# A change to a kernel

A Trainium2 kernel in raw Bass for eight cores. Each change is traced through the code before it is run; then its result is given, and at the end why.

## The inputs

From the reference program:

~~~python
D_MODEL = 2048
BATCH = 4
SEQ = 2048
DEPTH = 1
GRID_W = 64
CTX_LEN = 256
HEAD_DIM = 128
N_Q_HEADS = 12
N_KV_HEADS = 4
Q_PER_KV = N_Q_HEADS // N_KV_HEADS
N_FOURIER_GROUPS = 4
FOURIER_GROUP_DIM = 128
ATTN_WIDTH = N_Q_HEADS * HEAD_DIM
KV_WIDTH = N_KV_HEADS * HEAD_DIM
FOURIER_WIDTH = N_FOURIER_GROUPS * FOURIER_GROUP_DIM
IN_WIDTH = ATTN_WIDTH + 2 * KV_WIDTH + FOURIER_WIDTH
MIX_WIDTH = ATTN_WIDTH + FOURIER_WIDTH
D_FF = 4 * D_MODEL
Q_BLOCK = 128
ROPE_THETA = 10000.0
ROPE_AXIS_DIM = HEAD_DIM // 2
N_MOD = 6
EPS = 1e-6
kernel_name = "hybrid_gqa_fourier_dit_prefix_layer"
def setup_inputs(seed: int = 0) -> dict:
    key = jax.random.key(seed)
    ks = jax.random.split(key, 16)
    f32 = jnp.float32
    n = lambda k, shape, s: jax.random.normal(k, shape, f32) * s
    return {
        "x": n(ks[0], (BATCH, SEQ, D_MODEL), 1.0),
        "c": n(ks[1], (BATCH, D_MODEL), 1.0),
        "ctx": n(ks[2], (BATCH, CTX_LEN, D_MODEL), 1.0),
        "c_ctx": n(ks[3], (D_MODEL,), 1.0),
        "w_ada": n(ks[4], (DEPTH, D_MODEL, N_MOD * D_MODEL), D_MODEL ** -0.5),
        "b_ada": n(ks[5], (DEPTH, N_MOD * D_MODEL), 0.02),
        "norm1_g": 1.0 + n(ks[6], (DEPTH, D_MODEL), 0.02),
        "w_in": n(ks[7], (DEPTH, D_MODEL, IN_WIDTH), D_MODEL ** -0.5),
        "q_norm_g": 1.0 + n(ks[8], (DEPTH, HEAD_DIM), 0.02),
        "k_norm_g": 1.0 + n(ks[9], (DEPTH, HEAD_DIM), 0.02),
        "w_fourier": n(ks[10], (DEPTH, N_FOURIER_GROUPS, FOURIER_GROUP_DIM, FOURIER_GROUP_DIM), FOURIER_GROUP_DIM ** -0.5),
        "w_out": n(ks[11], (DEPTH, MIX_WIDTH, D_MODEL), MIX_WIDTH ** -0.5),
        "norm2_g": 1.0 + n(ks[12], (DEPTH, D_MODEL), 0.02),
        "w_mlp1": n(ks[13], (DEPTH, D_MODEL, D_FF), D_MODEL ** -0.5),
        "w_mlp2": n(ks[14], (DEPTH, D_FF, D_MODEL), D_FF ** -0.5),
        "final_norm_g": 1.0 + n(ks[15], (D_MODEL,), 0.02),
    }
~~~

## The kernel

This version passes the check below. Parts that the changes do not touch are left out, as marked.

~~~python
import numpy as np
from contextlib import ExitStack
import concourse.bass as bass
import concourse.mybir as mybir
from concourse.bass_utils import run_bass_kernel_spmd
F32 = mybir.dt.float32
BF16 = mybir.dt.bfloat16
ALU = mybir.AluOpType
AF = mybir.ActivationFunctionType
AX = mybir.AxisListType
D = 2048
SEQ = 2048
BATCH = 4
CTX = 256
NOWN = 1024
# ... lines 16 to 21 left out
KB = 1024
# ... lines 23 to 25 left out
NT = 18
# ... lines 27 to 30 left out
NQK = 42
QKU = [(t, 3) for t in range(NT)] + [(t, cb) for cb in range(3) for t in range(8)]
ADAORD = (2, 3, 5)
# ... lines 34 to 105 left out
def build_program():
    nc = bass.Bass("TRN2", target_bir_lowering=False)
    def din(name, shape, dt=F32):
        return nc.dram_tensor(name, list(shape), dt, kind="ExternalInput").ap()
# ... lines 110 to 117 left out
    g2col_d = din("g2col", [128, 16])
    w_in = din("w_in", [D, 3072])
    qkg_d = din("qkg", [128, 4, 128])
    wf_d = din("w_f", [4, 128, 128])
    w_out = din("w_out", [D, D])
    w1 = din("w1", [D, DFF])
    w2 = din("w2", [DFF, D])
    fg_d = din("fg_bc", [128, D])
    ident_d = din("ident", [128, 128])
    sel8_d = din("sel8", [128, 8])
    selr_d = din("selr", [128, 4, 128])
# ... lines 129 to 135 stand in the diff
    with ExitStack() as st:
        arena = st.enter_context(nc.sbuf_tensor("arena", [128, ARENA_BYTES // 4], F32))
        psum = st.enter_context(nc.psum_tensor("psum", [128, 4096], F32))
        def AV(off, nbytes, dt=F32):
            off, nbytes = int(off), int(nbytes)
            assert off % 4 == 0 and nbytes % 4 == 0 and off + nbytes <= ARENA_BYTES, (off, nbytes)
            a = arena[:, off // 4:(off + nbytes) // 4]
            if dt == BF16:
                a = a.bitcast(BF16)
            return a
        def PS(bank):
            return psum[:, bank * 512:(bank + 1) * 512]
        def PSB(bank):
            return psum[:, bank * 512:(bank + 1) * 512].bitcast(BF16)
        o = 0
        ident = AV(o, 256, BF16); o += 256
# ... lines 152 to 158 left out
        modcol = AV(o, 768).rearrange("p (m j r) -> p m j r", m=6, j=16); o += 768
        gs = AV(o, 192).rearrange("p (k j) -> p k j", k=3); o += 192
        stat = AV(o, 1408); o += 1408
        fcol = AV(o, 72); o += 72
        dcol = AV(o, 64); o += 64
        assert o <= 6.5 * KB
        base = 6.5 * KB
        WB = [AV(base, 16 * KB, BF16).rearrange("p (k n) -> p k n", k=16), AV(base + 16 * KB, 16 * KB, BF16).rearrange("p (k n) -> p k n", k=16)]
# ... lines 167 to 170 left out
        P0 = V0 + 18.5 * KB
        H0 = P0 + 16 * KB
        T0 = H0 + 72 * KB
# ... lines 174 to 176 left out
        PQ = AV(P0, 8 * KB, BF16).rearrange("p (v c n) -> p v c n", v=2, c=4)
        hT = AV(H0, 72 * KB, BF16).rearrange("p (t k n) -> p t k n", t=NT, k=16)
        XT = [AV(QT0 + i * 8 * KB, 8 * KB) for i in range(4)]
        XN = [AV(o_, 4 * KB, BF16) for o_ in (QT0 + 32 * KB, QT0 + 36 * KB, P0, P0 + 4 * KB)]
        JUNK1 = AV(T0 + 16 * KB, 4 * KB, BF16)
        MODROW1 = AV(QT0 + 40 * KB, 2 * KB)
        VT = [AV(QT0 + ((i + 4) % 8) * 4 * KB, 4 * KB, BF16).rearrange("p (k n) -> p k n", k=16) for i in range(8)]
# ... lines 184 to 197 stand in the diff
        SQ = AV(T0, 2 * KB)
        RA = [AV(T0 + 2 * KB + i * 2 * KB, 2 * KB) for i in range(2)]
        RB = [AV(T0 + 6 * KB + i * 2 * KB, 2 * KB) for i in range(2)]
        XB = [AV(T0 + 10 * KB + i * KB, KB, BF16) for i in range(3)]
        ROPE = [AV(T0 + 13 * KB + i * KB, KB).rearrange("p (a n) -> p a n", a=2) for i in range(7)]
        mixT = AV(H0, 32 * KB, BF16).rearrange("p (k n) -> p k n", k=16)
        FT = AV(H0 + 32 * KB, 16 * KB, BF16).rearrange("p (c a n) -> p c a n", c=4, a=2)
        PT = [AV(H0 + 48 * KB + i * 1536, 1536, BF16).rearrange("p (c n) -> p c n", c=2) for i in range(4)]
        ON = [AV(H0 + 54 * KB + i * 768, 768, BF16) for i in range(2)]
        ABT = [AV(H0 + 56 * KB + i * 2 * KB, 2 * KB, BF16).rearrange("p (a n) -> p a n", a=2) for i in range(2)]
        wcs = AV(H0 + 60 * KB, 2 * KB, BF16).rearrange("p (g d) -> p g d", g=8)
        cc_t = AV(H0 + 62 * KB, 512)
        sc_t = AV(H0 + 62 * KB + 512, 512)
# ... lines 211 to 217 stand in the diff
        WOF = AV(H0 + 32 * KB, 16 * KB, BF16).rearrange("p (k n) -> p k n", k=16)
        GT1 = AV(T0 + 4 * KB, 8 * KB)
        GT2 = AV(T0 + 12 * KB, 8 * KB)
        TMPE = [AV(E0 + i * 2 * KB, 2 * KB) for i in range(4)]
        JUNK2 = AV(T0, 4 * KB, BF16)
        XN2 = [AV(o_, 4 * KB, BF16) for o_ in (H0 + 48 * KB, H0 + 52 * KB, H0 + 60 * KB, E0 + 8 * KB)]
        h2T = mixT
        W2S0 = AV(H0 + 32 * KB, 16 * KB, BF16).rearrange("p (a n) -> p a n", a=4)
        W2S1 = AV(E0, 12 * KB, BF16).rearrange("p (a n) -> p a n", a=3)
        W2C = [[W2S0[:, j, :] for j in range(4)], [W2S1[:, j, :] for j in range(3)] + [AV(T0, 4 * KB, BF16)]]
        A2T = [AV(o_, 8 * KB, BF16).rearrange("p (j n) -> p j n", j=4) for o_ in (H0 + 64 * KB, T0 + 4 * KB)]
# ... lines 229 to 239 left out
        def sem(name):
            return st.enter_context(nc.semaphore(name))
        l_cc, l_cst, l_ident, l_qkg = sem('l_cc'), sem('l_cst'), sem('l_ident'), sem('l_qkg')
        l_xt = [sem('l_xt%d' % i) for i in range(4)]
        l_ada = [sem('l_ada%d' % i) for i in range(3)]
        l_adk = [sem('l_adk%d' % i) for i in range(3)]
        l_adb = [sem('l_adb%d' % i) for i in range(4)]
        l_wb = [sem('l_wb%d' % i) for i in range(2)]
        l_rope = [sem('l_rope%d' % i) for i in range(7)]
        l_ft, l_alt, l_four, l_selr, l_wof = sem('l_ft'), sem('l_alt'), sem('l_four'), sem('l_selr'), sem('l_wof')
        l_gt = [sem('l_gt%d' % i) for i in range(2)]
        l_acc = [sem('l_acc%d' % i) for i in range(8)]
        l_w2 = [sem('l_w2s%d' % i) for i in range(2)]
        l_fg, s_out = sem('l_fg'), sem('s_out')
        d_init, a_silu = sem('d_init'), sem('a_silu')
        a_xst, d_xn, p_xfl, d_xev = sem('a_xst'), sem('d_xn'), sem('p_xfl'), sem('d_xev')
# ... lines 256 to 262 stand in the diff
        p_adk, p_vp, d_vrow = sem('p_adk'), sem('p_vp'), sem('d_vrow')
        p_s, a_pt, p_pv, d_on = sem('p_s'), sem('a_pt'), sem('p_pv'), sem('d_on')
        p_b6, d_b6, p_b7, d_b7, p_adb = sem('p_b6'), sem('d_b6'), sem('p_b7'), sem('d_b7'), sem('p_adb')
        p_o, d_oacc = sem('p_o'), sem('d_oacc')
        a_n2, d_n2x, p_n2, d_n2e, a_n2e = sem('a_n2'), sem('d_n2x'), sem('p_n2'), sem('d_n2e'), sem('a_n2e')
# ... lines 268 to 293 stand in the diff
            for jb in range(4):
                ins = e.matmul(PS(bank)[32 * jb:32 * jb + 32, :], lhsT=STP[:, kc, :], rhs=slots[p % len(slots)][:, kc % 2, jb * 512:(jb + 1) * 512],
                               start=kc == 0, stop=kc == 15, skip_group_check=True)
            return ins
        def pe_select(e, bank, row):
            for q in range(4):
                ins = e.matmul(PS(bank)[:, q * 8:(q + 1) * 8], lhsT=row[:, q * 128:(q + 1) * 128], rhs=sel8, start=True, stop=True)
            return ins
        def pe_flip_x(e, t, b0):
            e.wait_ge(d_xn, t + 1)
            for half in range(2):
                if t == 2:
                    e.wait_ge(d_xev, half + 1)
                if t > 2:
                    e.wait_ge(d_xev, 2 * (t - 1) + half + 1)
                for k8 in range(8):
                    kc = half * 8 + k8
                    ins = e.transpose(out=PSB(b0 + half)[:, k8 * 128:(k8 + 1) * 128], in_=XN[t % 4][:, kc * 128:(kc + 1) * 128], identity=ident)
                ins.then_inc(p_xfl, 1)
        def pe_ada1(e, m, kc):
            if kc % 2 == 0:
                e.wait_ge(l_ada[(kc // 2) % 3], ada1_need(m, kc // 2))
            if kc == 0 and m == 0:
                e.wait_ge(d_modc, 1)
            ins = pe_modulation(e, m, kc, 7, ADA1, kc // 2)
            if kc % 2 or kc == 15:
                ins.then_inc(p_ada1, 1)
        def pe_tokens(e):
            e.wait_ge(a_silu, 1)
            for kc in range(14):
                pe_ada1(e, 1, kc)
            e.wait_ge(l_ident, 16)
            pe_flip_x(e, 0, 4)
            pe_flip_x(e, 1, 2)
            for kc in (14, 15):
                pe_ada1(e, 1, kc)
            e.wait_ge(d_mrow, 1)
            e.wait_ge(l_cst, 80)
# ... lines 332 to 339 stand in the diff
                if t >= 4:
                    e.wait_ge(a_vev, t - 3)
# ... lines 342 to 349 stand in the diff
                    kc += 2
        def pe_project_u(e, i, n):
            if n == 0:
                e.wait_ge(l_wb[1], 64)
# ... lines 354 to 356 left out
            elif n % 2 == 0:
                e.wait_ge(a_uf, UF_DONE[n // 2 - 2])
            else:
                e.wait_ge(d_pq, (3, 5)[n // 2 - 2])
            for k in range(16):
# ... lines 362 to 368 stand in the diff
                    pe_project_u(e, i, n)
                    if n in U_TICKS:
                        pe_ada1(e, 0, kc)
                        pe_ada1(e, 0, kc + 1)
                        kc += 2
        def pe_qk_flip(e, u, bank):
            if u in (16, 17):
                e.wait_ge(d_qctx, u - 15)
            else:
                e.wait_ge(g_xb, pool_adds(u))
            for h in range(4):
                ins = e.transpose(out=PSB(bank)[:, h * 128:(h + 1) * 128], in_=XB[u % 3][:, h * 128:(h + 1) * 128], identity=ident)
            return ins
        def pe_adk(e, tick):
            if tick < 16:
# ... lines 384 to 390 stand in the diff
            elif tick == 17:
                e.wait_ge(d_mrow, 3)
                pe_select(e, 7, MODROWK).then_inc(p_sel, 1)
        def pe_qk_unit(e, u, t, slot, ending):
            for k in range(16):
                ins = e.matmul(PS(bank_qk(u)), lhsT=hT[:, t, k, :], rhs=WB[slot][:, k, :], start=k == 0, stop=ending and k == 15)
            if ending:
# ... lines 398 to 463 stand in the diff
            if k == 1:
                e.wait_ge(a_ra, NQK)
                e.wait_ge(a_qev, NQK - 3)
# ... lines 467 to 470 left out
            for i in range(2):
                ch = pr * 2 + i
                ins = e.matmul(PS(b0 + i)[:, 0:GH * 128].rearrange("p (g n) -> p g n", g=GH), lhsT=kT[:, kh, ch * 128:(ch + 1) * 128],
# ... lines 474 to 489 left out
        def pe_ada2(e, what, m, a, t7):
            if what == 'mm':
# ... lines 492 to 494 left out
                if a % 2 == 0:
                    e.wait_ge(l_adb[i % 4], 16 * (i // 4 + 1))
# ... lines 497 to 506 left out
        def pe_fourier(e, what, x, g, c, t6):
# ... lines 508 to 522 left out
            elif what == 'x':
                e.wait_ge(l_alt, 16)
                e.matmul(PS(6), lhsT=EXT[:, g * 128:(g + 1) * 128], rhs=ALT[:, x * 512:(x + 1) * 512], start=False, stop=True).then_inc(p_b6, 1)
            else:
                if c == 0:
                    e.wait_ge(d_b6, t6)
                ab = ABT[(x * 4 + g) % 2]
                ins = e.matmul(PS(6), lhsT=wcs[:, 4 * c + g, :], rhs=ab[:, c, :], start=c == 0, stop=c == 1)
                if c == 1:
# ... lines 532 to 537 stand in the diff
                    pe_scores(e, k + 2)
                pe_values(e, k)
                for it, t6, t7 in PLAN[k]:
                    if it[0] == 'back':
                        if it[1] == NQK - 3:
                            e.wait_ge(a_qev, NQK - 3)
                        else:
                            e.wait_ge(d_b6, t6)
                        pe_qk_flip(e, it[1], 6).then_inc(p_b6, 1)
                    elif it[0] == 'vb':
                        e.wait_ge(d_vrow, 1)
# ... lines 549 to 551 left out
                        e.matmul(PS(7), lhsT=SELR[:, it[1], :], rhs=VROW, start=True, stop=True).then_inc(p_b7, 1)
# ... lines 553 to 562 left out
        def pe_n2flip(e, g, kps):
            for kp in kps:
                bank = 4 + kp % 4
# ... lines 566 to 596 left out
        def pe_mlp_up(e, b, j, tgs):
            if j == 0 and tgs[0] == 0:
                e.wait_ge(l_wb[b % 2], 16 * (6 + b // 2) + 48 * (b % 2))
# ... lines 600 to 615 left out
        def pe_mlp_down(e, idx, bs, t, cp):
            js = [(b, j) for b in bs for j in range(4)]
            b0 = 4 + (idx % 2) * 2
            for n, (b, j) in enumerate(js):
# ... lines 620 to 622 left out
                for ci in range(2):
                    cb = cp * 2 + ci
# ... lines 625 to 660 left out
        def act_v(e, t):
            e.wait_ge(p_v, t + 1)
            e.copy(out=V1[:, t, :, 0:128], in_=PS(t % 4).rearrange("p (h d) -> p h d", h=NKV)).then_inc(a_vev, 1)
        def act_tokens(e):
            e.wait_ge(l_cc, 16)
            e.wait_ge(d_init, 1)
# ... lines 667 to 676 left out
        def act_shift(e, kc):
            v = hT[:, 0:8, kc, :]
            e.activation(out=v, in_=v, func=AF.Identity, bias=modcol[:, 0, kc, 0:1], scale=1.0).then_inc(a_sh, 1)
        def act_fourier_input(e):
            for c in range(4):
# ... lines 682 to 686 left out
                if c >= 2:
                    e.wait_ge(d_pq, (3, 5)[c - 2])
                e.copy(out=UF[c % 2], in_=PS(bank_u(n))).then_inc(a_uf, 1)
                if c % 2 == 0:
                    e.mul(out=UF[2], in_=PS(bank_u(n)), mul=fcol[:, c * 4 + 2:c * 4 + 3]).then_inc(a_uf, 1)
        def act_qk_scale(e, u):
# ... lines 693 to 700 left out
            ins.then_inc(a_ra, 1)
        def act_qk(e):
            for u, (t, cb) in enumerate(QKU):
                c = st12(u)
                e.wait_ge(p_qk, u + 1)
                if u == 0:
                    e.wait_ge(d_modc, 2)
# ... lines 708 to 711 left out
                    act_qk_scale(e, u - 1)
                if u >= 3:
                    v = u - 3
# ... lines 715 to 736 stand in the diff
                src = psum[:, b0 * 512:(b0 + 2) * 512].rearrange("p (c n) -> p c n", c=2)[:, :, 0:GH * 128]
                e.activation(out=PT[k % 4], in_=src, func=AF.Exp, scale=SCALE).then_inc(a_pt, 1)
        def act_n2flip(e, g, kps):
            for kp in kps:
# ... lines 741 to 743 left out
                e.activation(out=h2T[:, kc, g * 512:(g + 1) * 512], in_=PSB(4 + kp % 4)[:, 512:1024], func=AF.Identity,
                             scale=gs[:, 2, kc:kc + 1], bias=modcol[:, 3, kc, 0:1]).then_inc(a_n2e, 1)
        def act_output(e):
            e.wait_ge(d_b7, N7)
            e.wait_ge(d_gs, 3)
# ... lines 749 to 794 left out
        def dve_norm_x(e, t):
# ... lines 796 to 799 left out
            e.tensor_scalar(out=XN[t % 4], in0=XT[t % 4], scalar1=col(c + 2), scalar2=None, op0=ALU.mult).then_inc(d_xn, 1)
        def dve_flip_x(e, t, b0):
            k = 1 if t >= 16 else 0
            for half in range(2):
                e.wait_ge(p_xfl, 2 * t + half + 1)
                e.tensor_tensor(out=hT[:, t, half * 8:(half + 1) * 8, :], in0=PSB(b0 + half).rearrange("p (k n) -> p k n", k=8),
                                in1=gs[:, k, half * 8:(half + 1) * 8].unsqueeze(2).to_broadcast([128, 8, 128]), op=ALU.mult).then_inc(d_xev, 1)
        def dve_columns(e, m, bank, done):
            e.tensor_tensor(out=modcol[:, m].rearrange("p (j q) r -> p q j r", q=4), in0=PS(bank)[:, 0:32].rearrange("p (q j r) -> p q j r", q=4, j=4),
                            in1=bcol[:, m].rearrange("p (j q) -> p q j", q=4).unsqueeze(3).to_broadcast([128, 4, 4, 2]), op=ALU.add).then_inc(done, 1)
        def dve_gs(e, k, m, r, gcol):
            e.scalar_tensor_tensor(out=gs[:, k, :], in0=modcol[:, m, :, r], scalar=1.0, in1=gcol, op0=ALU.add, op1=ALU.mult).then_inc(d_gs, 1)
        def dve_tokens(e):
            e.memset(STP, 0.0).then_inc(d_init, 1)
# ... lines 814 to 823 stand in the diff
            e.tensor_copy(out=MODROW1, in_=PS(7)).then_inc(d_mrow, 1)
            e.wait_ge(p_sel, 1)
            e.wait_ge(l_cst, 80)
            dve_columns(e, 1, 7, d_modc)
            e.wait_ge(d_modc, 1)
            dve_gs(e, 0, 1, 0, g1col)
            dve_gs(e, 1, 1, 1, g1col)
            e.wait_ge(d_gs, 2)
            dve_flip_x(e, 0, 4)
# ... lines 833 to 840 stand in the diff
            t = (i // 4) * 8 + i % 4
            e.scalar_tensor_tensor(out=VT[i], in0=hT[:, t + 4], scalar=fcol[:, 16:17],
                                   in1=hT[:, t], op0=ALU.mult, op1=ALU.add).then_inc(d_fold, 1)
        def dve_shift(e, kc):
            v = hT[:, 0:8, kc, :]
            e.tensor_scalar(out=v, in0=v, scalar1=modcol[:, 0, kc, 0:1], scalar2=None, op0=ALU.add).then_inc(d_sh, 1)
        def dve_fourier_input(e):
            e.wait_ge(d_xn, NT)
            e.wait_ge(d_xev, 2 * NT)
            dve_fold(e, 0)
            dve_fold(e, 2)
            for c, (n_, m_) in enumerate(FP):
# ... lines 853 to 855 left out
                bank = bank_u(2 * c + 1)
                e.wait_ge(p_u, 2 * c + 2)
                e.wait_ge(a_uf, UF_DONE[c])
                for v in range(2):
                    ucur = UF[2] if v == 1 and c % 2 == 0 else UF[c % 2]
                    e.scalar_tensor_tensor(out=PQ[:, v, c, :], in0=PS(bank), scalar=fcol[:, c * 4 + v:c * 4 + v + 1], in1=ucur,
                                           op0=ALU.mult, op1=ALU.add).then_inc(d_pq, 1)
                if c == 0:
                    e.tensor_copy(out=UFX, in_=PS(bank)[0:1, :]).then_inc(d_pq, 1)
        def dve_k_first(e):
            e.wait_ge(p_ada1, 14)
            e.memset(SHB, 0.0).then_inc(d_shb, 1)
            e.wait_ge(p_ada1, 16)
            e.tensor_copy(out=MODROW1, in_=PS(7)).then_inc(d_mrow, 1)
            e.wait_ge(p_sel, 2)
# ... lines 871 to 885 stand in the diff
            e.wait_ge(a_ra, u + 1)
            if t < 16:
                r = rope_no(u)
# ... lines 889 to 893 left out
                for f in range(2):
                    e.tensor_tensor(out=x5(rb)[:, :, :, f, :], in0=x5(ra)[:, :, :, 1 - f, :], in1=sin4[:, :, f, :].unsqueeze(1).to_broadcast([128, 4, 2, 32]),
                                    op=ALU.mult).then_inc(d_qrb, 1)
                e.wait_ge(d_qrb, 2 * r + 2)
                e.tensor_tensor(out=x3(ra), in0=x3(ra), in1=rope[:, 0, :].unsqueeze(1).to_broadcast([128, 4, 128]), op=ALU.mult).then_inc(d_qcos, 1)
            else:
                e.wait_ge(p_qfl, u - 2)
                e.wait_ge(l_qkg, 16)
# ... lines 902 to 923 stand in the diff
                        e.tensor_copy(out=MODROWK, in_=PS(7)).then_inc(d_mrow, 1)
                    if tick == 17:
                        e.wait_ge(p_sel, 3)
                        dve_columns(e, 4, 7, d_modc)
                    tick += 1
# ... lines 929 to 944 stand in the diff
                    if it[0] == 'back':
                        tv, cv = QKU[it[1]]
                        e.wait_ge(p_b6, t6 + 1)
                        e.tensor_copy(out=qT[:, cv * 4:(cv + 1) * 4, tv * 128:(tv + 1) * 128],
                                      in_=PSB(6)[:, 0:512].rearrange("p (h n) -> p h n", h=4)).then_inc(d_b6, 1)
                    elif it[0] == 'vb':
# ... lines 951 to 957 left out
                    elif it[0] == 'ada':
                        what, m, a = it[1:]
                        if what == 'row':
                            e.wait_ge(p_adb, 8 * (ADAORD.index(m) + 1))
# ... lines 962 to 965 left out
                        elif what == 'add':
# ... lines 967 to 969 left out
                            e.tensor_tensor(out=g, in0=PS(7), in1=g, op=ALU.add).then_inc(d_b7, 1)
# ... lines 971 to 981 left out
                    elif it[0] == 'flip':
                        qt, kh = divmod(it[1], NKV)
                        e.wait_ge(p_b6, t6 + 1)
                        e.tensor_copy(out=mixT[:, kh * GH:(kh + 1) * GH, qt * 128:(qt + 1) * 128],
                                      in_=PSB(6)[:, 0:GH * 128].rearrange("p (g n) -> p g n", g=GH)).then_inc(d_b6, 1)
# ... lines 987 to 999 left out
        def dve_n2flip(e, g, kps):
            for kp in kps:
                kc = kp * 2
                e.wait_ge(p_n2, 8 * g + kp + 1)
                e.tensor_scalar(out=h2T[:, kc, g * 512:(g + 1) * 512], in0=PSB(4 + kp % 4)[:, 0:512], scalar1=gs[:, 2, kc:kc + 1],
                                scalar2=modcol[:, 3, kc, 0:1], op0=ALU.mult, op1=ALU.add).then_inc(d_n2e, 1)
        def dve_n2x(e, t):
            e.wait_ge(a_n2, 3 * t + 3)
            e.tensor_scalar(out=XN2[t % 4], in0=ACC[t], scalar1=col(st3(50 + t) + 2), scalar2=None, op0=ALU.mult).then_inc(d_n2x, 1)
        def dve_output(e):
            e.wait_ge(d_b7, N7)
            for cb in range(4):
                ca = slice(cb * 512, (cb + 1) * 512)
                for t in range(8):
# ... lines 1014 to 1017 left out
                    e.tensor_tensor(out=TMPE[n % 4], in0=PS(n % 3), in1=GT1[:, ca], op=ALU.mult).then_inc(d_oacc, 1)
# ... lines 1019 to 1021 left out
                    e.tensor_tensor(out=ACC[t][:, ca], in0=ACC[t][:, ca], in1=TMPE[n % 4], op=ALU.add).then_inc(d_oacc, 1)
# ... lines 1023 to 1031 left out
        def dve_down(e, idx, t, cp):
            b0 = 4 + (idx % 2) * 2
            for ci in range(2):
                cb = cp * 2 + ci
# ... lines 1036 to 1041 left out
                e.tensor_tensor(out=ACC[t][:, ca], in0=PS(b0 + ci), in1=ACC[t][:, ca], op=ALU.add).then_inc(d_bacc, 1)
        def dve_finish(e, t):
# ... lines 1044 to 1047 left out
            for h in range(2):
                hs = slice(h * 1024, (h + 1) * 1024)
                e.scalar_tensor_tensor(out=ACC[t][:, hs], in0=ACC[t][:, hs], scalar=col(c + 2), in1=FGB[:, hs], op0=ALU.mult, op1=ALU.mult).then_inc(d_fin, 1)
        def dve_mlp(e):
# ... lines 1052 to 1055 left out
            for t in range(8):
# ... lines 1057 to 1060 left out
                e.tensor_tensor(out=col(c), in0=col(c2), in1=col(c2 + 1), op=ALU.add).then_inc(d_fst, 1)
# ... lines 1062 to 1064 left out
        def pool_w(e, s, src):
            e.dma_start(out=WB[s], in_=src.rearrange("(k p) n -> p k n", p=128)).then_inc(l_wb[s], 16)
        def pool_ada(e, m, p, slot, done):
            e.dma_start(out=slot, in_=w_ada[p * 256:p * 256 + 256, m * D:(m + 1) * D].rearrange("(a p) n -> p a n", p=128)).then_inc(done, 16)
        def pool_tokens(e):
            e.dma_start(out=ident, in_=ident_d[:, :]).then_inc(l_ident, 16)
# ... lines 1071 to 1075 left out
            for q in range(4):
                e.wait_ge(d_xn, WU_XN[q])
                e.dma_start(out=WB[1][:, q * 4:(q + 1) * 4, :], in_=w_in[q * 512:(q + 1) * 512, 5 * 512:6 * 512].rearrange("(k p) n -> p k n", p=128)).then_inc(l_wb[1], 16)
            for p in range(8):
# ... lines 1080 to 1082 left out
                if p == 6:
                    e.wait_ge(p_v, NT)
                    pool_w(e, 0, w_in[:, 3 * 512:4 * 512])
                pool_ada(e, 0, p, ADA1[p % 3], l_ada[p % 3])
        def pool_gains(e, u):
            if u < NQK and QKU[u][0] < 16:
# ... lines 1089 to 1092 left out
                e.tensor_tensor(out=ROPE[r % 7], in0=ROPE[r % 7], in1=qkg[:, gi:gi + 2, :], op=ALU.mult).then_inc(g_rope, 1)
        def pool_xb(e, u):
            if QKU[u][0] < 16:
                e.wait_ge(d_qcos, rope_no(u) + 1)
                if u >= 3:
                    e.wait_ge(p_qfl, u - 2)
                e.tensor_tensor(out=XB[u % 3], in0=RA[u % 2], in1=RB[u % 2], op=ALU.add).then_inc(g_xb, 1)
        def pool_qk(e):
            for p in range(3):
                e.wait_ge(p_u, (3, 7, 8)[p])
                pool_ada(e, 4, p, ADAK[p], l_adk[p])
            tick = 0
            for u, (t, cb) in enumerate(QKU):
                if u == 0:
                    pool_gains(e, 0)
                    pool_gains(e, 1)
                pool_gains(e, u + 2)
# ... lines 1110 to 1118 stand in the diff
                        pool_ada(e, 4, p + 3, ADAK[p % 3], l_adk[p % 3])
                    tick += 1
                if u == NT - 1:
                    e.wait_ge(p_qk, NT)
# ... lines 1123 to 1132 stand in the diff
                if t == 7 and cb == 1:
                    e.wait_ge(p_qk, NT + 16)
# ... lines 1135 to 1143 stand in the diff
                        i = ADAORD.index(it[2]) * 8 + it[3] // 2
                        if i + 4 < 24:
                            e.wait_ge(p_adb, i + 1)
                            pool_ada(e, ADAORD[(i + 4) // 8], (i + 4) % 8, ADA2[i % 4], l_adb[i % 4])
# ... lines 1148 to 1150 left out
        def pool_w2(e, b):
# ... lines 1152 to 1159 left out
            for j in range(4):
                e.tensor_tensor(out=W2C[b % 2][j], in0=W2C[b % 2][j], in1=GT2, op=ALU.mult).then_inc(g_w2, 1)
# ... lines 1162 to 1188 left out
        def sp_tokens(e):
# ... lines 1190 to 1194 left out
            e.dma_start(out=fcol, in_=fold_d[:, :]).then_inc(l_cst, 16)
# ... lines 1196 to 1201 left out
            e.wait_ge(l_wb[0], 16)
# ... lines 1203 to 1206 left out
        def sp_rope(e):
            e.wait_ge(p_ada1, 16)
            for u in range(NQK):
                t = QKU[u][0]
                if t < 16:
# ... lines 1212 to 1214 left out
                    if r == 22:
                        e.wait_ge(p_qk, NT)
# ... lines 1217 to 1244 left out
        with nc.Block() as block:
            @block.tensor
            def _(e):
# ... lines 1248 to 1254 left out
            def _(e):
# ... lines 1256 to 1262 left out
            def _(e):
# ... lines 1264 to 1270 left out
            def _(e):
# ... lines 1272 to 1276 left out
            def _(e):
# ... lines 1278 to 1292 left out
def _consts():
# ... lines 1294 to 1304 left out
    rope = np.stack([cos, sin], axis=1).astype(f)
    dft, orders, alts, folds = [], [], [], []
    for half in range(2):
        own, oth = _order(half)
        orders.append((own, oth))
        n = np.concatenate([own[:256], oth[:256]]).astype(np.int64)
        k = own.astype(np.int64)
        ang = 2.0 * np.pi * ((n[:, None] * k[None, :]) % SEQ).astype(np.float64) / SEQ
        tc, ts = np.cos(ang), np.sin(ang)
# ... lines 1314 to 1320 stand in the diff
            pb, qb, qa = np.full(128, sg), np.full(128, -sg), np.ones(128)
            if sp == c * 128:
                pb[0], qb[0], qa[0] = 0.0, 1.0, 0.0
            fold[:, c * 4:c * 4 + 4] = np.stack([pb, qb, qa, (1.0 + sg) * (1.0 + pb)], axis=1)
        fold[:, 16] = sg
        fold[:, 17] = 1.0 + sg
        folds.append(fold)
    c = np.arange(128, dtype=np.int64)
    angc = 2.0 * np.pi * ((c[:, None] * c[None, :]) % 128).astype(np.float64) / 128
    cc = (np.cos(angc) / 512.0).astype(f)
    sc = (-np.sin(angc) / 512.0).astype(f)
# ... lines 1332 to 1340 left out
def _in_maps(x, c, ctx, c_ctx, w_ada, b_ada, norm1_g, w_in, q_norm_g, k_norm_g, w_fourier,
             w_out, norm2_g, w_mlp1, w_mlp2, final_norm_g):
    K = _consts()
# ... lines 1344 to 1350 left out
    shared = dict(
# ... lines 1352 to 1357 left out
        ident=K['ident'], sel8=K['sel8'], selr=K['selr'], dft_cc=K['cc'], dft_sc=K['sc'],
# ... lines 1359 to 1384 left out
~~~

## The check

Each version is built for the chip and then run in the instruction-level simulator with its race detector on. The run must end, and the outputs must be finite and agree with the reference within bounds. A version can fail by a data race, a semaphore race, a deadlock, NaN or inf, wrong values, a read of memory that it has not written, or a refusal by the build. The simulator fills memory that was never written with NaN and refuses most reads of bytes that still belong to an earlier tile. The race detector takes semaphore waits and drains, with what follows from them, as order. Queue order serves between TensorE's matmuls and transposes, except in the row-tile case below; on another engine it does not order a compute instruction's write after an earlier compute instruction's read, whatever the distance. It also counts as data races, when nothing orders them, two engines on one PSUM bank and 32-partition quadrant, reads included; two matmuls from different row tiles of one tiling mode into one bank and quadrant; and two Pool instructions in which different Q7 cores both read or both write the same 16 partitions, the cores being counted from each operand's start partition. A wait on an engine's compute instruction covers its earlier compute instructions. Most reads of SBUF or PSUM bytes last written under another tensor's name are refused, padding included.

## Change 1, to the kernel above

~~~diff
--- before.py
+++ after.py
@@ -129,7 +129,7 @@
     rope_d = din("rope", [SEQ, 2, 128])
     dft_d = din("dft", [512, 2, NOWN])
     fold_d = din("fold", [128, 18])
-    alt_d = din("dft_alt", [1, NOWN])
+    alt_d = din("dft_alt", [3, NOWN])
     cc_d = din("dft_cc", [128, 128])
     sc_d = din("dft_sc", [128, 128])
     out_d = nc.dram_tensor("out", [NOWN, D], F32, kind="ExternalOutput").ap()
@@ -184,14 +184,14 @@
         UF = [AV(QT0 + 32 * KB + i * 2 * KB, 2 * KB) for i in range(3)]
         ADA1 = [AV(o_, 8 * KB, BF16).rearrange("p (a n) -> p a n", a=2) for o_ in (T0, T0 + 8 * KB, P0 + 8 * KB)]
         ADAK = [AV(QT0 + i * 8 * KB, 8 * KB, BF16).rearrange("p (a n) -> p a n", a=2) for i in (2, 0, 1)]
-        ADA2 = [AV(base + i * 8 * KB, 8 * KB, BF16).rearrange("p (a n) -> p a n", a=2) for i in range(4)]
+        ADA2 = [AV(base + i * 8 * KB, 8 * KB, BF16).rearrange("p (a n) -> p a n", a=2) for i in (2, 3, 0, 1)]
         SHB = AV(P0 + 8 * KB, 4 * KB, BF16).rearrange("p (k n) -> p k n", k=16)
         RV = AV(T0, 2 * KB)
         KHI = AV(QT0 + 32 * KB, KB, BF16)
         KROW = AV(P0 + 13 * KB, KB, BF16)
         ONE2 = AV(T0 + 20 * KB, 512, BF16).rearrange("p (a n) -> p a n", a=2)
         sgn = AV(T0 + 20 * KB + 512, 4)
-        EXT = AV(P0 + 12 * KB, KB, BF16)[0:1, :]
+        EXT = AV(P0 + 12 * KB, KB, BF16)[0:3, :]
         UFX = AV(QT0 + 38 * KB, 2 * KB)[0:1, :]
         MODROWK = AV(P0 + 14 * KB, 2 * KB)
         VROW = MODROWK
@@ -211,7 +211,7 @@
         wf_t = AV(H0 + 63 * KB, 2 * KB).rearrange("p (g d) -> p g d", g=4)
         MODROW2 = AV(H0 + 65 * KB, 2 * KB)
         SELR = AV(H0 + 67 * KB, 2 * KB).rearrange("p (j n) -> p j n", j=4)
-        ALT = AV(H0 + 69 * KB, 2 * KB, BF16)[0:1, :]
+        ALT = AV(H0 + 69 * KB, 2 * KB, BF16)[0:3, :]
         ACC = [AV(P0, 8 * KB), AV(P0 + 8 * KB, 8 * KB)] + [AV(QT0 + t * 8 * KB, 8 * KB) for t in range(6)]
         E0 = QT0 + 48 * KB
         assert E0 + 12 * KB <= P0
@@ -256,7 +256,7 @@
         p_ada1, d_mrow, p_sel, d_modc, d_gs = sem('p_ada1'), sem('d_mrow'), sem('p_sel'), sem('d_modc'), sem('d_gs')
         p_v, a_vev = sem('p_v'), sem('a_vev')
         d_fold, p_u, a_uf, d_pq = sem('d_fold'), sem('p_u'), sem('a_uf'), sem('d_pq')
-        d_shb, p_shk, d_krow, p_shp, d_ub = sem('d_shb'), sem('p_shk'), sem('d_krow'), sem('p_shp'), sem('d_ub')
+        d_shb, p_shk, d_krow = sem('d_shb'), sem('p_shk'), sem('d_krow')
         d_sh, a_sh = sem('d_sh'), sem('a_sh')
         p_qk, a_qst, d_qred, a_ra, d_qrb, d_qcos, d_qctx = (sem('p_qk'), sem('a_qst'), sem('d_qred'), sem('a_ra'), sem('d_qrb'), sem('d_qcos'), sem('d_qctx'))
         g_rope, g_xb, p_qfl, a_qev = sem('g_rope'), sem('g_xb'), sem('p_qfl'), sem('a_qev')
@@ -268,26 +268,36 @@
         p_a, a_a2, p_b, d_bacc, g_w2 = sem('p_a'), sem('a_a2'), sem('p_b'), sem('d_bacc'), sem('g_w2')
         a_fs, d_fst, d_fin = sem('a_fs'), sem('d_fst'), sem('d_fin')
         PLAN, N6, N7 = attention_plan()
-        SHIFT_TICKS = (15, 16, 17)
-        U_TICKS = (1, 2, 4)
+        SHIFT_TICKS = (16, 17)
+        U_TICKS = (1, 3, 5, 7)
+        NOPEN = 6
         WU_XN = (6, 9, 12, 14)
         FP = ((0, 2), (1, 3), (4, 6), (5, 7))
         UF_DONE = (2, 3, 5, 6)
-        ACT_KC = (1, 3, 5, 7, 9, 11)
-        DVE_KC = (0, 2, 4, 6, 8, 10, 12, 13, 14, 15)
-        K4_TICKS = [0] * 6 + [2 if t % 3 == 0 else 1 for t in range(6, NT)]
+        ACT_KC = (1, 3, 5, 7, 9, 11, 13, 15)
+        DVE_KC = (0, 2, 4, 6, 8, 10, 12, 14)
+        LATE_FLIPS = {13: (7, 8), 14: (9,), 15: (10, 11), 16: (12,), 17: (13, 14)}
+        K4_TICKS = [0] * 6 + [2 if t in (6, 12) else 1 for t in range(6, NT)]
         def ada1_need(m, p):
             return 16 * ((0 if m == 1 else (3, 3, 2)[p % 3]) + p // 3 + 1)
         def bank_u(n):
             return (18 + n) % 4
         def bank_qk(u):
-            return (26 + u) % 4
+            return (2 + u) % 4 if u < 4 else u if u < NOPEN else u % 4
+        def bank_s(k):
+            return 2 - 2 * (k % 2)
+        def bank_flip(v):
+            return 4 + (v + 2) % 3
         def a_item(b, j, tg):
             return 8 * b + (4 * tg + j if b == 0 else 2 * j + tg)
         def b7_full(m, a):
             return {2: 3 + a, 3: 7, 5: 8 + a}[m]
         def norm_ahead(t):
-            return (t + 3,) if t < 6 else (9, 10) if t == 6 else (t + 4,) if t + 4 < NT else ()
+            return ((3,), (), (4,), (5,), (6, 7), (8, 9))[t] if t < 6 else (t + 4,) if t + 4 < NT else ()
+        def flip_ahead(t):
+            return ((2,), (), (3,), (4,), (5,), (6, 7))[t] if t < 6 else (t + 2,) if t + 2 < NT else ()
+        def flips_behind(u):
+            return (u - 6,) if u < 13 else LATE_FLIPS[u] if u < 18 else (u - 3,)
         def xt_done(t):
             return 16 * (t // 4 + 1)
         def pe_modulation(e, m, kc, bank, slots, p):
@@ -332,8 +342,8 @@
             pe_select(e, 7, MODROW1).then_inc(p_sel, 1)
             kc = 0
             for t in range(NT):
-                if 0 < t < NT - 2:
-                    pe_flip_x(e, t + 2, 4)
+                for n in flip_ahead(t):
+                    pe_flip_x(e, n, 4)
                 e.wait_ge(d_xev, 2 * t + 2)
                 if t == 0:
                     e.wait_ge(l_wb[0], 16)
@@ -342,8 +352,6 @@
                 for k in range(16):
                     ins = e.matmul(PS(t % 4), lhsT=hT[:, t, k, :], rhs=WB[0][:, k, :], start=k == 0, stop=k == 15)
                 ins.then_inc(p_v, 1)
-                if t == 0:
-                    pe_flip_x(e, 2, 4)
                 if t in SHIFT_TICKS:
                     pe_ada1(e, 0, kc)
                     pe_ada1(e, 0, kc + 1)
@@ -362,7 +370,7 @@
                 ins = e.matmul(PS(bank_u(n)), lhsT=VT[i][:, k, :], rhs=WB[1][:, k, :], start=k == 0, stop=k == 15)
             ins.then_inc(p_u, 1)
         def pe_fourier_input(e):
-            kc = 6
+            kc = 4
             for c, pair in enumerate(FP):
                 for a, i in enumerate(pair):
                     n = 2 * c + a
@@ -384,7 +392,7 @@
                 if tick % 2 == 0:
                     e.wait_ge(l_adk[(tick // 2) % 3], 16 * (tick // 6 + 1))
                 if tick == 0:
-                    e.wait_ge(d_ub, 5)
+                    e.wait_ge(d_modc, 2)
                 ins = pe_modulation(e, 4, tick, 7, ADAK, tick // 2)
                 if tick % 2:
                     ins.then_inc(p_adk, 1)
@@ -398,66 +406,76 @@
                 ins.then_inc(p_qk, 1)
         def pe_k_row(e, u, t):
             e.matmul(PS(bank_qk(u)), lhsT=ONE2[:, 1 if t >= 16 else 0, :], rhs=KROW, start=False, stop=True).then_inc(p_qk, 1)
-        def pe_shift_row(e, bank, slot, done):
+        def pe_shift_rows(e):
             for k in range(16):
-                ins = e.matmul(PS(bank), lhsT=SHB[:, k, :], rhs=WB[slot][:, k, :], start=k == 0, stop=k == 15)
-            ins.then_inc(done, 1)
+                e.matmul(PS(6)[0:64, :], lhsT=SHB[:, k, 0:64], rhs=WB[1][:, k, :], start=k == 0, stop=k == 15, skip_group_check=True)
+                ins = e.matmul(PS(6)[64:128, :], lhsT=SHB[:, k, 64:128], rhs=WB[0][:, k, :], start=k == 0, stop=k == 15, skip_group_check=True)
+            ins.then_inc(p_shk, 1)
+        def pe_value_row(e):
+            e.wait_ge(d_shb, 5)
+            e.wait_ge(l_wb[0], 64)
+            e.wait_ge(d_modc, 3)
+            for k in range(16):
+                ins = e.matmul(PS(7), lhsT=SHB[:, k, :], rhs=WB[0][:, k, :], start=k == 0, stop=k == 15)
+            ins.then_inc(p_vp, 1)
         def pe_k_first(e):
             e.wait_ge(l_wb[0], 32)
-            e.wait_ge(a_uf, 5)
-            pe_qk_unit(e, 0, 0, 0, False)
-            e.wait_ge(d_pq, 7)
-            pe_qk_unit(e, 1, 1, 0, False)
-            pe_ada1(e, 0, 12)
-            pe_ada1(e, 0, 13)
-            e.wait_ge(a_uf, 6)
-            pe_qk_unit(e, 2, 2, 0, False)
-            pe_ada1(e, 0, 14)
-            pe_ada1(e, 0, 15)
-            e.wait_ge(d_pq, 9)
-            pe_qk_unit(e, 3, 3, 0, False)
+            for u in range(NOPEN):
+                if u == 0:
+                    e.wait_ge(a_uf, 5)
+                elif u == 1:
+                    e.wait_ge(d_pq, 7)
+                elif u == 2:
+                    e.wait_ge(a_uf, 6)
+                elif u == 3:
+                    e.wait_ge(d_pq, 9)
+                pe_qk_unit(e, u, u, 0, False)
+                if u == 2:
+                    pe_ada1(e, 0, 12)
+                    pe_ada1(e, 0, 13)
+                if u == 4:
+                    pe_ada1(e, 0, 14)
+                    pe_ada1(e, 0, 15)
             e.wait_ge(d_mrow, 2)
             pe_select(e, 7, MODROW1).then_inc(p_sel, 1)
-            e.wait_ge(d_shb, 3)
-            pe_shift_row(e, 6, 0, p_shk)
+            e.wait_ge(d_shb, 4)
+            pe_shift_rows(e)
+            pe_adk(e, 0)
+            pe_adk(e, 1)
             e.wait_ge(d_krow, 2)
-            for u in range(4):
+            for u in range(NOPEN):
                 pe_k_row(e, u, u)
-            e.wait_ge(d_shb, 4)
-            e.wait_ge(d_modc, 2)
-            pe_shift_row(e, 7, 1, p_shp)
         def pe_qk(e):
             pe_k_first(e)
-            tick = 0
+            tick = 2
             for u, (t, cb) in enumerate(QKU):
-                if u < 4:
+                if u < NOPEN:
                     continue
                 slot = (0, 1, 0, 1)[0 if cb == 3 else cb + 1]
                 if cb < 3 and t == 0:
                     e.wait_ge(l_wb[slot], (80, 48, 96)[cb])
                 if u == NT:
-                    e.wait_ge(d_sh, 10)
-                    e.wait_ge(a_sh, 6)
-                e.wait_ge(a_ra, u - 3)
+                    e.wait_ge(d_sh, 8)
+                    e.wait_ge(a_sh, 8)
+                e.wait_ge(a_ra, u - 5 if u < 10 else u - 3)
                 pe_qk_unit(e, u, t, slot, cb < 3)
                 if cb == 3:
                     pe_k_row(e, u, t)
-                for v in (u - 4,) if u < 6 else (2, 3) if u == 6 else (u - 3,):
+                for v in flips_behind(u):
+                    if v == 0:
+                        e.wait_ge(d_krow, 4)
+                    if v == 1 or v == 2:
+                        e.wait_ge(a_ra, v + 4)
                     if v >= 3:
                         e.wait_ge(a_qev, v - 2)
-                    pe_qk_flip(e, v, 4 + v % 3).then_inc(p_qfl, 1)
+                    pe_qk_flip(e, v, bank_flip(v)).then_inc(p_qfl, 1)
                 for _ in range(K4_TICKS[t] if cb == 3 else 1 if cb == 0 and t >= 1 else 0):
                     pe_adk(e, tick)
                     tick += 1
-                if cb == 2 and t == 6:
-                    e.wait_ge(d_shb, 8)
-                    e.wait_ge(l_wb[0], 64)
-                    e.wait_ge(d_modc, 3)
-                    pe_shift_row(e, 7, 0, p_vp)
         def pe_scores(e, k):
             ui, pr = divmod(k, NPAIR)
             qt, kh = divmod(ui, NKV)
-            b0 = (k % 2) * 2
+            b0 = bank_s(k)
             if k == 0:
                 e.wait_ge(a_ra, NQK - 2)
                 e.wait_ge(a_qev, NT + 1)
@@ -532,6 +550,7 @@
                     ins.then_inc(p_b6, 1)
         def pe_attention(e):
             pe_scores(e, 0)
+            pe_value_row(e)
             pe_scores(e, 1)
             for k in range(NSTEP):
                 if k + 2 < NSTEP:
@@ -715,22 +734,23 @@
                     tv, cv = QKU[v]
                     e.wait_ge(p_qfl, v + 1)
                     if v == 0:
-                        e.wait_ge(d_ub, 5)
+                        e.wait_ge(d_krow, 4)
                         e.wait_ge(p_u, 8)
                     if v == NT:
                         e.wait_ge(p_adk, 8)
                     dst = kT[:, :, tv * 128:(tv + 1) * 128] if cv == 3 else qT[:, cv * 4:(cv + 1) * 4, tv * 128:(tv + 1) * 128]
-                    e.copy(out=dst, in_=PSB(4 + v % 3)[:, 0:512].rearrange("p (h n) -> p h n", h=4)).then_inc(a_qev, 1)
+                    e.copy(out=dst, in_=PSB(bank_flip(v))[:, 0:512].rearrange("p (h n) -> p h n", h=4)).then_inc(a_qev, 1)
                 e.wait_ge(d_qred, u + 1)
                 e.activation(out=stat[:, c + 4:c + 8], in_=stat[:, c:c + 4], func=AF.Ln, scale=1.0 / HD, bias=EPS).then_inc(a_qst, 1)
                 e.wait_ge(a_qst, 3 * u + 2)
                 e.activation(out=stat[:, c + 8:c + 12], in_=stat[:, c + 4:c + 8], func=AF.Exp, scale=-0.5).then_inc(a_qst, 1)
-                if 8 <= u < 14:
-                    act_shift(e, ACT_KC[u - 8])
+                if 5 <= u < 13:
+                    e.wait_ge(p_qk, 8)
+                    act_shift(e, ACT_KC[u - 5])
             act_qk_scale(e, NQK - 1)
         def act_attention(e):
             for k in range(NSTEP):
-                b0 = (k % 2) * 2
+                b0 = bank_s(k)
                 e.wait_ge(p_s, k + 1)
                 if k >= 4:
                     e.wait_ge(p_pv, k - 3)
@@ -814,10 +834,12 @@
             e.memset(V1[:, :, :, 128:129], 1.0).then_inc(d_init, 1)
             e.memset(ONE2, 0.0).then_inc(d_init, 1)
             e.wait_ge(d_init, 3)
-            e.memset(ONE2[0:2, 0, :], 1.0).then_inc(d_init, 1)
-            e.memset(ONE2[32:34, 1, :], 1.0).then_inc(d_init, 1)
+            e.memset(ONE2[64:66, 0, :], 1.0).then_inc(d_init, 1)
+            e.memset(ONE2[96:98, 1, :], 1.0).then_inc(d_init, 1)
             e.wait_ge(l_ident, 16)
-            e.scalar_tensor_tensor(out=sgn, in0=ident[:, 1:2], scalar=-1.0, in1=ident[:, 33:34], op0=ALU.mult, op1=ALU.subtract).then_inc(d_init, 1)
+            e.scalar_tensor_tensor(out=sgn, in0=ident[:, 2:3], scalar=-1.0, in1=ident[:, 65:66], op0=ALU.mult, op1=ALU.subtract).then_inc(d_init, 1)
+            e.wait_ge(d_init, 6)
+            e.tensor_tensor(out=sgn, in0=sgn, in1=ident[:, 97:98], op=ALU.subtract).then_inc(d_init, 1)
             dve_norm_x(e, 0)
             dve_norm_x(e, 1)
             e.wait_ge(p_ada1, 8)
@@ -833,8 +855,8 @@
             dve_flip_x(e, 1, 2)
             dve_norm_x(e, 2)
             for t in range(NT):
-                if t + 2 < NT:
-                    dve_flip_x(e, t + 2, 4)
+                for n in flip_ahead(t):
+                    dve_flip_x(e, n, 4)
                 for n in norm_ahead(t):
                     dve_norm_x(e, n)
         def dve_fold(e, i):
@@ -871,15 +893,18 @@
             dve_columns(e, 0, 7, d_modc)
             e.wait_ge(d_modc, 2)
             e.wait_ge(d_shb, 1)
-            e.tensor_copy(out=SHB[:, :, 0:2], in_=modcol[:, 0, :, 0:1].to_broadcast([128, 16, 2])).then_inc(d_shb, 1)
-            e.tensor_copy(out=SHB[:, :, 32:34], in_=modcol[:, 0, :, 1:2].to_broadcast([128, 16, 2])).then_inc(d_shb, 1)
+            e.tensor_copy(out=SHB[:, :, 0:3], in_=modcol[:, 0, :, 0:1].to_broadcast([128, 16, 3])).then_inc(d_shb, 1)
+            e.tensor_copy(out=SHB[:, :, 64:66], in_=modcol[:, 0, :, 0:1].to_broadcast([128, 16, 2])).then_inc(d_shb, 1)
+            e.tensor_copy(out=SHB[:, :, 96:98], in_=modcol[:, 0, :, 1:2].to_broadcast([128, 16, 2])).then_inc(d_shb, 1)
             e.wait_ge(p_shk, 1)
             e.wait_ge(d_pq, 9)
             e.tensor_copy(out=KHI, in_=PS(6)).then_inc(d_krow, 1)
             e.wait_ge(d_krow, 1)
-            e.wait_ge(d_init, 6)
+            e.wait_ge(d_init, 7)
             e.scalar_tensor_tensor(out=KROW, in0=KHI, scalar=sgn, in1=PS(6), op0=ALU.mult, op1=ALU.add).then_inc(d_krow, 1)
-            e.tensor_copy(out=SHB, in_=modcol[:, 0, :, 0:1].to_broadcast([128, 16, 128])).then_inc(d_shb, 1)
+            e.scalar_tensor_tensor(out=EXT, in0=KHI[0:3, :], scalar=sgn[0:3, :], in1=PS(6)[0:3, :], op0=ALU.mult, op1=ALU.add).then_inc(d_krow, 1)
+            e.wait_ge(d_krow, 3)
+            e.tensor_copy(out=EXT[0:1, :], in_=UFX).then_inc(d_krow, 1)
         def dve_qk_two(e, u):
             t, cb = QKU[u]
             ra, rb, xb = RA[u % 2], RB[u % 2], XB[u % 3]
@@ -902,22 +927,16 @@
                 e.tensor_tensor(out=x3(xb), in0=x3(ra), in1=qkg[:, 2, :].unsqueeze(1).to_broadcast([128, 4, 128]), op=ALU.mult).then_inc(d_qctx, 1)
         def dve_qk(e):
             dve_k_first(e)
-            tick = 0
+            tick = 2
             for u, (t, cb) in enumerate(QKU):
                 c = st12(u)
                 e.wait_ge(a_qst, 3 * u + 1)
                 e.tensor_reduce(out=stat[:, c:c + 4], in_=x3(SQ), axis=AX.X, op=ALU.add).then_inc(d_qred, 1)
                 if u >= 1:
                     dve_qk_two(e, u - 1)
-                if 8 <= u < 18:
-                    dve_shift(e, DVE_KC[u - 8])
-                if u == 2:
-                    e.wait_ge(p_shp, 1)
-                    e.wait_ge(d_pq, 9)
-                    for c in range(4):
-                        e.scalar_tensor_tensor(out=PQ[:, 0, c, :], in0=PS(7), scalar=fcol[:, c * 4 + 3:c * 4 + 4], in1=PQ[:, 0, c, :],
-                                               op0=ALU.mult, op1=ALU.add).then_inc(d_ub, 1)
-                    e.scalar_tensor_tensor(out=EXT, in0=PS(7)[0:1, :], scalar=fcol[0:1, 17:18], in1=UFX, op0=ALU.mult, op1=ALU.add).then_inc(d_ub, 1)
+                if 5 <= u < 13:
+                    e.wait_ge(p_qk, 8)
+                    dve_shift(e, DVE_KC[u - 5])
                 for _ in range(K4_TICKS[t] if cb == 3 else 1 if cb == 0 and t >= 1 else 0):
                     if tick == 16:
                         e.wait_ge(p_adk, 8)
@@ -929,16 +948,12 @@
                 if cb == 0 and t == 5:
                     e.wait_ge(d_modc, 3)
                     dve_gs(e, 2, 4, 0, g2col)
-                    e.tensor_tensor(out=dcol, in0=modcol[:, 0, :, 1], in1=modcol[:, 0, :, 0], op=ALU.subtract).then_inc(d_shb, 1)
-                    e.wait_ge(p_shp, 1)
-                    e.memset(SHB, 0.0).then_inc(d_shb, 1)
-                    e.wait_ge(d_shb, 6)
-                    e.tensor_copy(out=SHB[:, :, 0:1], in_=modcol[:, 0, :, 0:1]).then_inc(d_shb, 1)
+                    e.tensor_tensor(out=dcol, in0=modcol[:, 0, :, 1], in1=modcol[:, 0, :, 0], op=ALU.subtract).then_inc(d_gs, 1)
+                    e.wait_ge(d_gs, 4)
                     e.tensor_copy(out=SHB[:, :, 32:33], in_=dcol.unsqueeze(2)).then_inc(d_shb, 1)
-                if cb == 2 and t == 6:
-                    e.wait_ge(p_vp, 1)
-                    e.tensor_copy(out=VROW, in_=PS(7)).then_inc(d_vrow, 1)
             dve_qk_two(e, NQK - 1)
+            e.wait_ge(p_vp, 1)
+            e.tensor_copy(out=VROW, in_=PS(7)).then_inc(d_vrow, 1)
         def dve_attention(e):
             for k in range(NSTEP):
                 for it, t6, t7 in PLAN[k]:
@@ -1110,9 +1125,9 @@
                 if u >= 1:
                     pool_xb(e, u - 1)
                 if u == 1:
-                    e.wait_ge(p_shp, 1)
+                    e.wait_ge(p_shk, 1)
                     pool_w(e, 1, w_in[:, 0:512])
-                for _ in range(K4_TICKS[t] if cb == 3 else 0):
+                for _ in range(2 if u == 1 else K4_TICKS[t] if cb == 3 else 0):
                     p = tick // 2
                     if tick % 2 and p + 3 < 8:
                         e.wait_ge(p_adk, p + 1)
@@ -1123,10 +1138,6 @@
                     pool_w(e, 0, w_in[:, 512:1024])
                     e.dma_start(out=FT, in_=dft_d.rearrange("(c p) a n -> p c a n", p=128)).then_inc(l_ft, 16)
                     e.dma_start(out=ALT, in_=alt_d[:, :]).then_inc(l_alt, 16)
-                if cb == 2 and t == 6:
-                    e.wait_ge(p_vp, 1)
-                    pool_ada(e, ADAORD[0], 0, ADA2[0], l_adb[0])
-                    pool_ada(e, ADAORD[0], 1, ADA2[1], l_adb[1])
                 if t == 7 and cb == 0:
                     e.wait_ge(p_qk, NT + 8)
                     pool_w(e, 1, w_in[:, 1024:1536])
@@ -1135,9 +1146,12 @@
                     pool_w(e, 0, w_in[:, 4 * 512:5 * 512])
             pool_xb(e, NQK - 1)
         def pool_attention(e):
-            e.wait_ge(p_qk, NQK)
-            pool_ada(e, ADAORD[0], 2, ADA2[2], l_adb[2])
-            pool_ada(e, ADAORD[0], 3, ADA2[3], l_adb[3])
+            for p in range(4):
+                if p == 0:
+                    e.wait_ge(p_qk, NQK)
+                if p == 2:
+                    e.wait_ge(p_vp, 1)
+                pool_ada(e, ADAORD[0], p, ADA2[p], l_adb[p])
             for k in range(NSTEP):
                 for it, t6, t7 in PLAN[k]:
                     if it[0] == 'ada' and it[1] == 'mm' and it[3] % 2:
@@ -1314,7 +1328,8 @@
         sp = np.where(n == 0)[0][0]
         ts[sp] = np.where(k % 2 == 0, 0.0, np.where(k % 4 == 1, 1.0, -1.0))
         dft.append(np.stack([tc, ts], axis=1).astype(f))
-        alts.append(np.where(k % 2 == 1, 0.0, np.where(k % 4 == 0, 1.0, -1.0)).astype(f).reshape(1, NOWN))
+        mean = np.where(k == 0, float(SEQ), 0.0)
+        alts.append(np.stack([np.where(k % 2 == 1, 0.0, np.where(k % 4 == 0, 1.0, -1.0)), mean, mean]).astype(f))
         sg = 1.0 if half == 0 else -1.0
         fold = np.zeros((128, 18), f)
         for c in range(4):
~~~

### Trace

1. The diff, hunk by hunk.
- `alt_d` becomes [3, NOWN], and `ALT` and `EXT` become three partitions.
- `ADA2` slot order is rotated over the WB bytes.
- `p_shp` and `d_ub` are dropped.
- `SHIFT_TICKS`, `U_TICKS`, `K4_TICKS`, `ACT_KC`, `DVE_KC`, `norm_ahead` and `bank_qk` change. `NOPEN`, `LATE_FLIPS`, `bank_s`, `bank_flip`, `flip_ahead` and `flips_behind` are new.
- PE: `pe_tokens` flips follow `flip_ahead`; `kc` starts at 4; `pe_shift_rows` puts u and K shift rows into bank 6; `pe_value_row` moves to attention; `pe_k_first` opens six units; `pe_qk` delays its flips and adds `a_ra` waits.
- ACT: new bank names, `d_krow` 4 in place of `d_ub` 5, and shifts at u 5..12.
- DVE: `ONE2` and `sgn` move to rows 64, 96 and 2/65/97; SHB columns change; `EXT` is built from bank 6; VROW is copied at the end.
- Pool: waits on `p_shk`, ticks 0 and 1 at u=1, ADA2 loads moved into attention. Constants: two mean rows.

2. Is the shift algebra right? SHB columns 0:3 give u rows 0..2 of PS(6); columns 64:66 and 96:98 give K rows.
`sgn` is -1 in rows 2, 65 and 97, so rows 1, 64 and 96 take the rounded high part and rows 2, 65 and 97 the remainder. `EXT[0:1, :]` is then overwritten by UFX after `d_krow` 3. The mean rows carry SEQ at k == 0.
The removed correction with half 0 (sg = 1) summed to 4*511 + 2 + 2 = 2048 at k = 0, the same figure, and to zero for sg = -1. The values agree.

3. Is `d_init` counted right? Three memsets give 3, two `ONE2` writes give 5, `sgn` gives 6, `e.wait_ge(d_init, 6)` guards the second `sgn` write, which gives 7. `e.wait_ge(d_init, 7)` precedes KROW, and PE's `d_krow` 2 carries that to `ONE2`.

4. Does the token pipeline keep its buffers?
The flip of t=2 into banks 4 and 5 waits `d_xev` 1 and 2, so tile 0 is evacuated. V for t=2 in bank 2 waits `d_xev` 6, past tile 1's use of bank 2. At t=5 PE flips 6 and 7; DVE normalised both at t=4. Norms 8 and 9 reuse XN[0] and XN[1], whose tiles 4 and 5 were flipped at t=3 and t=4. The lines of `dve_norm_x` that guard the reuse are left out.
The modulation chunks run 4 in `SHIFT_TICKS`, 8 in `U_TICKS`, 4 in `pe_k_first`: 16 in all.

5. Are the unit banks free? Units 0..5 take 2, 3, 0, 1, 4, 5.
u=6 takes bank 2 and waits `a_ra` 1 (unit 0); u=9 takes bank 1 and waits 4 (unit 3); u=10 takes bank 2 and waits 7 (unit 6); u=41 takes bank 1 and waits 38 (unit 37). Each wait names the previous owner.

6. Is the flip bank free? `bank_flip` gives v=0 bank 6, v=1 bank 4, v=2 bank 5.
Bank 6 held the shift rows: `e.wait_ge(d_krow, 4)` covers their readers. Banks 4 and 5 held units 4 and 5, so `e.wait_ge(a_ra, v + 4)` asks for 5 and 6, the scalings of units 4 and 5. Against a bank conflict these waits are sufficient. Whether ACT can deliver them in time is a separate question.

7. ACT by hand. Each iteration u waits `p_qk` u+1, calls `act_qk_scale(e, u - 1)` (one `a_ra`), then `if u >= 3:` sets `v = u - 3` and waits `e.wait_ge(p_qfl, v + 1)`. Neither `v = u - 3` nor the order of these lines is changed.
- u=3: scales unit 2, `a_ra` = 3, then waits `p_qfl` 1.
- u=4: scales unit 3, `a_ra` = 4, then waits `p_qfl` 2.
- u=5: would scale unit 4, giving `a_ra` = 5.

8. PE by hand. `flips_behind(u)` is `(u - 6,)` below 13.
- `pe_k_first` closes units 0..5, so `p_qk` = 6.
- u=6: waits `a_ra` 1, `p_qk` = 7, flip 0 after `d_krow` 4 and `g_xb`, `p_qfl` = 1. ACT leaves its iteration 3.
- u=7: waits `a_ra` 2, `p_qk` = 8, then flip 1 with `e.wait_ge(a_ra, v + 4)`, which is 5.

ACT is in iteration 4 with `a_ra` = 4, held at `p_qfl` 2. That second increment is the `then_inc(p_qfl, 1)` of flip 1, which PE issues only after `a_ra` 5. The fifth `a_ra` comes from `act_qk_scale(e, 4)`, which ACT issues only in iteration 5.
Could another instruction supply either count? The closing line of `act_qk_scale` adds one per unit, matching DVE's `a_ra, u + 1` and the final `a_ra, NQK`; lines 693 to 700 are left out, but a second increment would break those counts. `p_qfl` rises only at flips in `pe_qk`, and PE cannot pass flip 1. ACT runs its own stream in order (the Trainium skill calls ScalarE's queue strict FIFO), so iteration 5 cannot overtake. The cycle is closed on every schedule.

9. Could the lag work elsewhere? At u=10, flip 4 needs ACT only up to `a_ra` 7, which iteration 7 gives before its own `p_qfl` 5 wait; at u=12 the unit needs `a_ra` 9, given in iteration 9 before `p_qfl` 7. The six-unit lag matches `v = u - 3` exactly with no slack, so the extra demand for v=1 (5 where 4 is reachable) is one too many, and v=2 would repeat it with 6 against 5.

10. Remaining places, briefly. Pool at u=1 waits `p_shk` 1, issued before any `p_qk`, and `p_adk` 1 from tick 1 in `pe_k_first`. Ticks total 2 + 14 = 16 on all three engines. WB[1] is reloaded only after `p_shk`, so the u weights are intact. ADA2 slots 2 and 3 load before the value row is done, but they are WB[1] bytes (16 KB to 32 KB), which `p_qk` NQK frees; slots 0 and 1 of WB[0] wait `p_vp` 1. The `dcol` increment moves to `d_gs`, 4, and `pe_value_row` waits `d_shb` 5, which counts memset plus four copies. The selector rows in `selr` are not printed.

11. Weighing. The algebra, the bank handovers and the load order hold on the printed lines. The certain fault is the cycle of step 8: PE at unit 7 waits for the scaling of unit 4 while ACT waits for flip 1. No printed line before it shows a race. The forecast is a deadlock early in the K projection.

Verdict before the run: it deadlocks (chance of passing: 4 in 100).

### Result

The version deadlocked.

~~~text
DeadlockException: Deadlock detected!
simulate(): machine quiescent with 5 timeline(s) still parked — deadlock:
  Core 0: ACT waits for PE, PE waits for ACT.
  Core 0: ACT is stuck at I-11426 (EventSemaphore, just before kernel.py:742): p_qfl (Sem177) is 1 and must be >= 2. PE I-1215 (Matmult, kernel.py:388) would add 1, but comes 5 instructions after I-1210, where PE is stuck; 37 more instructions would add to it.
  Core 0: PE is stuck at I-1210 (EventSemaphore, just before kernel.py:388): a_ra (Sem171) is 4 and must be >= 5. ACT I-11440 (Activation, kernel.py:719) would add 1, but comes 14 instructions after I-11426, where ACT is stuck; 37 more instructions would add to it.
  Core 0: PL is stuck at I-16415 (EventSemaphore, just before kernel.py:1114): d_qcos (Sem173) is 4 and must be >= 5. DVE I-13936 (TensorTensor, kernel.py:923) would add 1, but comes 8 instructions after I-13928, where DVE is stuck; 35 more instructions would add to it.
  Core 0: SP is stuck at I-16872 (EventSemaphore, just before kernel.py:1235): d_qcos (Sem173) is 4 and must be >= 5. DVE I-13936 (TensorTensor, kernel.py:923) would add 1, but comes 8 instructions after I-13928, where DVE is stuck; 35 more instructions would add to it.
  Core 0: DVE is stuck at I-13928 (EventSemaphore, just before kernel.py:934): a_qst (Sem169) is 13 and must be >= 16. ACT I-11429 (Activation, kernel.py:744) would add 1, but comes 3 instructions after I-11426, where ACT is stuck; 112 more instructions would add to it.
~~~

## Trying a fix

Step 8 found this cycle. PE I-1210 is the `a_ra` 5 wait before flip 1. ACT I-11426 is the `p_qfl` 2 wait of iteration 4. DVE, Pool and SP only follow, on `a_qst` and `d_qcos`. Flips 1 and 2 therefore need a bank that held neither unit 4 nor unit 5: bank 6.

~~~diff
--- before.py
+++ after.py
@@ -288,5 +288,5 @@
             return 2 - 2 * (k % 2)
         def bank_flip(v):
-            return 4 + (v + 2) % 3
+            return 6 if v < 3 else 4 + (v + 2) % 3
         def a_item(b, j, tg):
             return 8 * b + (4 * tg + j if b == 0 else 2 * j + tg)
@@ -465,8 +465,6 @@
                     if v == 0:
                         e.wait_ge(d_krow, 4)
-                    if v == 1 or v == 2:
-                        e.wait_ge(a_ra, v + 4)
-                    if v >= 3:
-                        e.wait_ge(a_qev, v - 2)
+                    if v >= 1:
+                        e.wait_ge(a_qev, v if v < 4 else v - 2)
                     pe_qk_flip(e, v, bank_flip(v)).then_inc(p_qfl, 1)
                 for _ in range(K4_TICKS[t] if cb == 3 else 1 if cb == 0 and t >= 1 else 0):
~~~

Flips 0 to 3 share bank 6, each waiting for the copy of the one before; ACT gives `a_qev` 1, 2 and 3 in iterations 3, 4 and 5, needing only flips already issued. Flips 4 and 5 take banks 4 and 5 after units 10 and 11 waited for `a_ra` 7 and 8. By hand the later flips and ticks also advance. The remaining risk is a fault that the early deadlock hid, in the value row, `EXT` or left-out lines. Chance of passing: 77 in 100.

The patched version passed the check.

The pass, in the simulator and not on a chip, confirms that the patch cures the cycle and that the early deadlock hid no failure that the check still finds in the patched version. All six opened units stay. Given up is the bank rotation of flips 1 to 3: each waits for the copy before it. "Flips 1 and 2 therefore need a bank" is too strong for flip 2: in bank 4, waiting for unit 4's scaling, it would not close the cycle.

## Why change 1 failed

The deciding rule comes from the code: an engine's stream cannot pass an unmet wait, so a wait in front of a flip may ask of ACT only what it does before it needs that flip. Before the change the same wait on `p_qfl` stood in ACT, but units used banks 0 to 3, flips banks 4 to 6, and no flip in `pe_qk` had an `a_ra` wait of its own: the only such wait there was the `a_ra` u-3 before each unit, which ACT could meet. A chip would hang too; the Trainium skill's page on debugging hangs lists unsatisfiable waits as a cause.

The trace in hindsight. The trace's forecast was right, and step 8 decided it with the exact counts. It rested on lines left out of `act_qk_scale` and `act_qk`. The message settles that doubt for `a_ra`: 4, the one named and 37 more make 42, one per unit.

Step 10 holds if its slots are 8 KB places in the arena, but not if they are read as list indices: "ADA2 slots 2 and 3 load before the value row is done". The tuple `(2, 3, 0, 1)` puts `ADA2[0]` and `ADA2[1]` into WB[1], and these load before `p_vp`; `ADA2[2]` and `ADA2[3]` lie in WB[0] and wait. The safety conclusion stands. Its total of 16 ticks covers the K units only: PE and DVE count seven more while `cb == 0`.

The cycle that step 9 adds for v=2, 6 against 5, was not reached by the run. The patched version does not have it, as flip 2 waits `a_qev` 2 there. The guards that step 4 names as left out remain unseen, though the patched version passed with them in place.

To carry over. When a change delays an instruction that another engine waits for, or puts a wait on that engine in front of it, run both streams by hand for the first trips and compare how far that engine can get before it needs this very instruction.
